# A change to a kernel

A Trainium2 kernel in raw Bass. Each change is traced through the code before it is run; then its result is given, and at the end why.

## The inputs

From the reference program:

~~~python
D_MODEL = 1024
BATCH = 1
SEQ = 128
DEPTH = 2
DEC_BATCH = 1
DEC_SEQ = 256
PAST_LEN = 128
GRID_W = 64
NA_HEADS = 8
NA_HEAD_DIM = 64
NA_WIDTH = NA_HEADS * NA_HEAD_DIM
WIN_R = 8
WIN_C = 16
NA_QB = WIN_C
NA_KBW = 2 * WIN_C
CTX_QBLOCK = 128
NEG_INF = -1e30
RET_HEADS = 4
RET_DK = 64
RET_DV = 128
RET_QK_WIDTH = RET_HEADS * RET_DK
RET_V_WIDTH = RET_HEADS * RET_DV
RET_CHUNK = 64
RET_GN_EPS = 1e-5
ROPE_BASE = 10000.0
RWKV_HEADS = 8
RWKV_N = 64
RWKV_WIDTH = RWKV_HEADS * RWKV_N
RWKV_LORA_W = 64
RWKV_LORA_A = 64
RWKV_LORA_G = 128
RWKV_DECAY_SCALE = 0.606531
RWKV_GN_EPS = 64e-5
RWKV_SIZES = (RWKV_WIDTH, RWKV_WIDTH, RWKV_WIDTH, RWKV_LORA_W, RWKV_LORA_W, RWKV_LORA_A, RWKV_LORA_A, RWKV_LORA_G)
RWKV_SHIFT_WIDTH = 3 * RWKV_WIDTH + 2 * RWKV_LORA_W + 2 * RWKV_LORA_A + RWKV_LORA_G
N_BRANCH = 3
BRANCH_WIDTH = 512
P_IN = 3 * NA_WIDTH + 2 * RET_QK_WIDTH + 2 * RET_V_WIDTH + RWKV_SHIFT_WIDTH + N_BRANCH * D_MODEL
PEER_HEADS = 8
PEER_NKEYS = 128
~~~

The reference program's inputs, by name, type and shape:

~~~text
x_prompt: float32 [1, 128, 1024]
x_sample: float32 [1, 256, 1024]
cache_na_k: float32 [1, 2, 8, 128, 64]
cache_na_v: float32 [1, 2, 8, 128, 64]
state_ret: float32 [1, 2, 2, 4, 64, 128]
state_rwkv: float32 [1, 2, 2, 8, 64, 64]
c: float32 [1, 1024]
c_ctx: float32 [1024]
w_mod: float32 [2, 1024, 6144]
b_mod: float32 [2, 6144]
w_in: float32 [2, 1024, 8064]
na_rpb: float32 [2, 8, 15, 31]
ret_decay_logit: float32 [2, 2, 4]
ret_gn_w: float32 [2, 512]
ret_gn_b: float32 [2, 512]
rwkv_mu: float32 [2, 1920]
rwkv_w0: float32 [2, 2, 512]
rwkv_w_up: float32 [2, 2, 64, 512]
rwkv_a0: float32 [2, 2, 512]
rwkv_a_up: float32 [2, 2, 64, 512]
rwkv_g_up: float32 [2, 128, 512]
rwkv_k_k: float32 [2, 512]
rwkv_k_a: float32 [2, 512]
rwkv_r_k: float32 [2, 8, 64]
rwkv_gn_w: float32 [2, 512]
rwkv_gn_b: float32 [2, 512]
w_br: float32 [2, 3, 512, 1024]
w_out: float32 [2, 1024, 1024]
ln_a_g: float32 [2, 1024]
ln_a_b: float32 [2, 1024]
ln_f_g: float32 [2, 1024]
ln_f_b: float32 [2, 1024]
peer_wq: float32 [2, 1024, 1024]
peer_keys: float32 [2, 8, 2, 128, 64]
peer_u: float32 [2, 16384, 1024]
peer_v: float32 [2, 16384, 1024]
~~~

## The kernel

This version passes the check below. Parts that the changes do not touch are left out, as marked.

~~~python
from contextlib import ExitStack
import numpy as np
import concourse.bass as bass
from concourse import mybir
ALU = mybir.AluOpType
ACT = mybir.ActivationFunctionType
F32 = mybir.dt.float32
U32 = mybir.dt.uint32
BF16 = mybir.dt.bfloat16
X_AXIS = mybir.AxisListType.X
P = 128
D = 1024
KT = D // P
DEPTH = 2
NT = 3
T = NT * P
NSEQ = 2
# ... lines 18 to 29 left out
ALPHA = float((2 * DEPTH) ** 0.25)
# ... lines 31 to 41 left out
NPAR = sum(n for _, n in PARAMS)
PAR = {}
for _name, _n in PARAMS:
    PAR[_name] = sum(n for m, n in PARAMS[:[x for x, _ in PARAMS].index(_name)])
def shape_constants():
# ... lines 47 to 92 left out
    where, cols, n = {}, [], 0
    for k, v in parts.items():
        cols.append(np.asarray(v, np.float32))
        where[k] = slice(n, n + v.shape[1])
        n += v.shape[1]
    return np.ascontiguousarray(np.concatenate(cols, 1)), where
CONSTS, WHERE = shape_constants()
TILES = {"p": 1, "s": 2}
FIRST = {"p": 0, "s": 1}
def per_mix(tag):
    nt = TILES[tag]
# ... lines 104 to 120 left out
                       ("rw_Tc", 10), ("rw_XYp", 10), ("rw_rhs", 1), ("rw_rhsc", 1), ("rw_alpha", 2), ("rw_alphac", 2),
                       ("rw_o", 1), ("rw_S", 1)):
        n[name] = each * steps
    for name in ("gate_spread", "gate_set"):
        n[name] = 4
    for name in ("gate_mm", "gate_act", "branch_mm", "branch_dve"):
        n[name] = 24
    for name in ("out_mm", "row_T"):
        n[name] = 2 * nt
    n["hrow"] = 2
    n.update({"merged": 8, "ln_in": 32, "x_mid": nt, "keys_in": 16, "query_mm": 8, "query_act": 8, "score_mm": 16,
              "score_act": 16})
    units = len(UNITS[tag])
    rows = P * nt
    n.update({"chosen": units, "final_tops": units, "final_exp": units, "u_used": rows, "v_used": rows, "strip": rows // 4 * s,
              "row_gelu": rows // GROUP, "row_w": rows // GROUP, "no_T": 4 * nt * s, "w_T": 4 * nt * s,
              "peer_res": 2 * nt, "lnf_in": 32, "x_done": nt})
    return n
GROUP = 16
UNITS = {"p": [(0, 0, 2), (0, 2, 2), (0, 4, 4)], "s": [(0, 0, 2), (0, 2, 2), (0, 4, 4), (1, 0, 4), (1, 4, 4)]}
# ... lines 141 to 147 stand in the diff
FIRST_STAYS = {m: m == ("s", 0) for m in MIXES}
NARROW = {m: m == ("p", 1) for m in MIXES}
N_MOD = 12 * DEPTH
MOD_STEPS = N_MOD + 2
RIDE = {"m": {"norm": (0, 5, 1), "proj": (5, 5, 39), "ret": (5, 11, 2), "prep": (11, 14, 3), "scan": (14, 26, 12),
              "gate": (26, 26, 24), "branch": (26, 26, 12), "out": (26, 26, 8), "query": (26, 26, 16)},
        "s": {"norm": (-9, -9, 1), "proj": (-9, 50, 39), "ret": (50, 56, 2), "prep": (56, 59, 3), "scan": (59, 84, 24),
              "gate": (84, 114, 24), "branch": (114, 124, 12), "out": (124, 130, 8), "query": (130, 158, 16)},
        "p": {"norm": (0, 8, 1), "proj": (8, 130, 39), "ret": (130, 146, 2), "prep": (146, 160, 3), "scan": (160, 206, 12),
              "gate": (206, 251, 24), "branch": (251, 273, 12), "out": (273, 288, 8), "query": (288, 318, 16)}}
def build(nc, a, out):
    y_prompt, y_sample, new_na_k, new_na_v, new_state_ret, new_state_rwkv = out
    ctx = ExitStack()
    with ctx:
        def sb(name, shape, dt=F32):
            return ctx.enter_context(nc.sbuf_tensor(name, shape, dt))
        sems = {}
        def sem(name):
            if name not in sems:
                sems[name] = ctx.enter_context(nc.semaphore(name))
            return sems[name]
        const = sb("const", [P, WHERE["reverse"].start])
        X = sb("X", [P, NT, D])
        hT = sb("hT", [P, KT, T])
        gate = sb("gate", [P, 2, NSEQ, D])
        lnp = sb("lnp", [P, 2, D])
        ring = sb("ring", [P, 2, RING])
        arena = sb("arena", [P, 28416])
# ... lines 176 to 182 left out
        pair = [ctx.enter_context(nc.psum_tensor(f"pair{i}", [P, D], F32)) for i in range(3)]
        ps = [v[:, 512 * c:512 * (c + 1)] for v in pair for c in range(2)]
        row_sum = ctx.enter_context(nc.psum_tensor("row_sum", [P, D], F32))
        ps += [row_sum[:, 0:512], row_sum[:, 512:D]]
        def K(name):
            return const[:, WHERE[name]]
        def area(at, n, **kw):
            v = arena[:, at:at + n]
            return v.rearrange(kw.pop("r"), **kw) if kw else v
# ... lines 192 to 196 left out
        def linker(eng, key):
            def link(ins):
                chain[key] += 1
                ins.then_inc(sem(key + "_chain"), 1)
                eng.wait_ge(sem(key + "_chain"), chain[key])
            return link
        turns = {"square_ready": 0, "root_ready": 0, "row_square": 0, "row_root": 0}
        def rsqrt(dve, link, ins, v, eps, op, asked="square_ready", given="root_ready"):
# ... lines 205 to 213 left out
        def dve_layer_norm(dve, link, dst, src, st=None, **kw):
            st = stat if st is None else st
# ... lines 216 to 219 left out
            rsqrt(dve, link, nc.vector.bn_aggr(st[:, 12:14], st[:, 0:12]), st[:, 13:14], EPS, ALU.add, **kw)
# ... lines 221 to 227 left out
        for tag_, l_ in MIXES[1:]:
            SEQ += [(tag_, l_, c) for c in range(23)]
        SLOT = [n % 4 if n < WIDE else n % 2 for n in range(len(SEQ))]
        TURN = [SLOT[:n].count(SLOT[n]) for n in range(len(SEQ))]
        LAST_IN = [max([m for m in range(n) if SLOT[m] == SLOT[n]], default=None) for n in range(len(SEQ))]
        CHUNK_NO = {e: n for n, e in enumerate(SEQ)}
        def chunk_source(kind, l, c):
# ... lines 235 to 244 left out
            if c < 3:
                return a["w_br"][l, c].rearrange("(k p) n -> p k n", p=P), 4, D
# ... lines 247 to 250 left out
        def slot(n, k, w):
            room = ring[:, SLOT[n], :] if SLOT[n] < 2 else area(14208 + RING * (SLOT[n] - 2), RING)
            return room[:, 0:k * w].rearrange("p (k n) -> p k n", k=k)
        def chunk_here(eng, kind, l, c):
            n = CHUNK_NO[kind, l, c]
            eng.wait_ge(sem(f"chunk_in{SLOT[n]}"), 16 * (TURN[n] + 1))
            _, k, w = chunk_source(kind, l, c)
            return slot(n, k, w)
        def chunk_released(eng, n):
            kind, l, c = SEQ[n]
            if kind == "mod":
                eng.wait_ge(sem("mod_mm"), 12 * l + c + 1)
            elif c < 10:
                eng.wait_ge(sem("proj"), before(kind, l, "proj") + min(4 * c + 4, NZ))
            elif c < 16:
                eng.wait_ge(sem("gate_mm"), before(kind, l, "gate_mm") + 4 * (c - 10) + 4)
            elif c < 19:
                eng.wait_ge(sem("branch_mm"), before(kind, l, "branch_mm") + 8 * (c - 16) + 8)
            elif c < 21:
                eng.wait_ge(sem("out_mm"), before(kind, l, "out_mm") + 2 * TILES[kind] + c - 20)
            else:
                eng.wait_ge(sem("query_mm"), before(kind, l, "query_mm") + 4 * (c - 21) + 4)
        STAGE = 14208 + 2 * RING
        crow = area(STAGE, 128)
        prow = area(STAGE + 128, 256, r="p (l n) -> p l n", l=DEPTH)
        biasT = area(STAGE + 384, 96, r="p (l z) -> p l z", l=DEPTH)
        sil_tmp = area(STAGE + 480, 32)
        silT = area(STAGE + 512, 256, r="p (k m) -> p k m", m=32)
        mrow = area(STAGE + 768, 1024, r="p (b n) -> p b n", b=2)
# ... lines 280 to 312 left out
        def dve_par(dve, l):
            dve.wait_ge(sem("par_T"), l + 1)
            nc.vector.tensor_copy(pars[:, l, :], ps[4 + l][:, 0:NPAR])
            for z, n, one in ((0, 8, 0.0), (8, 8, 1.0), (16, 16, 0.0), (32, 8, 1.0), (40, 8, 0.0)):
                ins = nc.vector.tensor_scalar(biasT[:, l, z:z + n], ps[4 + l][:, NPAR + z:NPAR + z + n], one, None, ALU.add)
# ... lines 318 to 363 left out
        def dve_mod(dve):
            def out(g):
                l, c = divmod(g, 12)
                dve.wait_ge(sem("mod_spread"), g + 1)
                nc.vector.tensor_tensor(modT[:, l, 4 * c:4 * c + 4, :],
                                        mod_bank(g)[:, 0:8].rearrange("p (z s) -> p z s", s=2),
                                        biasT[:, l, 4 * c:4 * c + 4].rearrange("p (z o) -> p z o", o=1)
                                        .to_broadcast([P, 4, 2]), ALU.add).then_inc(sem("mod_out"), 1)
# ... lines 372 to 390 left out
        def mix(tag, l, pump):
            nt = TILES[tag]
            t0 = FIRST[tag]
            sample = tag == "s"
            seq = t0
            T = P * nt
            STEP = 2 * nt
            NCH = 2 * nt
            tokens = slice(P * t0, P * t0 + T)
            nth = 2 * l + t0
            par = pars[:, l, :]
            def consts_here(eng):
                if nth == 0:
                    eng.wait_ge(sem("const_rest"), 16)
            def at(name, n):
                return before(tag, l, name) + n
            def mix_before(eng):
                if nth:
                    eng.wait_ge(sem("hrow"), at("hrow", 0))
            ZT = arena[:, 0:NZ * T].rearrange("p (z t) -> p z t", t=T)
            oT = arena[:, NZ * T:(NZ + 12) * T].rearrange("p (b z t) -> p b z t", b=3, t=T)
            TMP = (NZ + 12) * T
            XN = TMP
            def xnorm(t):
                return area(XN + D * t, D)
# ... lines 416 to 418 left out
            def first_rows_done(eng):
                if narrow:
                    eng.wait_ge(sem("u_used"), before("s", 0, "u_used") + P)
            def dve_norm_tile(dve, link, k, t):
                dve_layer_norm(dve, link, xnorm(t), X[:, t0 + t, :]).then_inc(sem("normed"), 1)
# ... lines 424 to 444 left out
            def act_norm(act, k):
# ... lines 446 to 449 left out
                def evict(t):
                    for hh in range(2):
                        q = 2 * t + hh
                        act.wait_ge(sem("norm_T"), at("norm_T", 2 * nt * k + q + 1))
                        for i in range(4):
                            kk = 4 * hh + i
                            j = 24 * k
                            ins = nc.scalar.activation(hT[:, kk, P * (t0 + t):P * (t0 + t + 1)],
                                                       norm_bank(k, q)[:, P * i:P * (i + 1)],
                                                       ACT.Identity, bias=modT[:, l, j + kk, seq:seq + 1],
                                                       scale=modT[:, l, j + 8 + kk, seq:seq + 1])
# ... lines 461 to 476 left out
            def z_out_wait(eng, z):
                eng.wait_ge(sem("z_dve" if z % 2 else "z_act"), at("z_dve" if z % 2 else "z_act", z // 2 + 1))
            def pe_proj(pe):
# ... lines 480 to 482 left out
                for z in range(NZ):
# ... lines 484 to 493 left out
                    for k in range(KT):
                        ins = nc.tensor.matmul(z_bank(z), w[:, k, P * j:P * (j + 1)], hT[:, k, tokens],
# ... lines 496 to 499 left out
                    elif z >= NA_TILES:
                        pe_na_step(pe, z - NA_TILES)
            def act_proj(act):
                consts_here(act)
                for z in range(NZ):
# ... lines 505 to 510 left out
                    elif z >= NA_TILES:
# ... lines 512 to 528 left out
            NB = TMP
            if sample:
                bias = area(NB, 4096, r="p (u k) -> p u k", u=16)
                ckin = area(NB + 4096, 512)
                cvin = area(NB + 4608, 512)
                ckT = area(NB + 5120, 512, r="p (z t) -> p z t", z=4)
                reverse = area(NB + 8192, P)
                NV = NB + 5632
                ktok0 = None
            else:
                NV = NB + 512
                ktok0 = area(NB, 512)
                bias = ckin = cvin = ckT = reverse = None
            vtok = area(NV, 512 * nt, r="p (t f) -> p t f", t=nt)
            SW = 384 if sample else P
            Sx = [area(NV + 512 * nt + b * SW, SW) for b in range(2)]
            PT = [area(NV + 512 * nt + (2 + b) * SW, SW).rearrange("p (j q) -> p j q", q=P) for b in range(2)]
            NU = HN * nt
            NJ = SW // P
            def pe_bias(pe, part):
# ... lines 549 to 551 left out
                for i in range(4):
                    col = NB + 512 * (4 * part + i)
                    ins = nc.tensor.matmul(ps[i][:, :], reverse, arena[:, col:col + 512], start=True, stop=True)
                ins.then_inc(sem("bias_turned"), 1)
            def dve_bias(dve, part):
                dve.wait_ge(sem("bias_turned"), at("bias_turned", part + 1))
                for i in range(4):
                    col = NB + 512 * (4 * part + i)
                    ins = nc.vector.tensor_tensor(arena[:, col:col + 512].rearrange("p (a b) -> p a b", b=GRID_W),
                                                  ps[i][:, :].rearrange("p (a b) -> p a b", b=GRID_W),
                                                  K("window").rearrange("p (o b) -> p o b", o=1).to_broadcast([P, 8, GRID_W]),
                                                  ALU.add)
                ins.then_inc(sem("bias_ready"), 1)
            def z_ready(eng, tiles=NZ):
                eng.wait_ge(sem("z_act"), at("z_act", (tiles + 1) // 2))
                eng.wait_ge(sem("z_dve"), at("z_dve", tiles // 2))
# ... lines 568 to 619 left out
            def pe_na_turn(pe, m):
                if 0 <= m < NU:
# ... lines 622 to 624 left out
                    elif m >= 2:
# ... lines 626 to 630 left out
            def pe_na_step(pe, n):
# ... lines 632 to 649 left out
                if m >= 0:
# ... lines 651 to 655 left out
                    cols = slice(64 * h, 64 * h + 64)
                    if sample:
                        for j, v in enumerate((vtok[:, 0, cols], vtok[:, 1, cols], cvin[:, cols])):
                            ins = nc.tensor.matmul(dst, v, PT[m % 2][:, j, :], start=(j == 0), stop=(j == 2))
                    else:
                        ins = nc.tensor.matmul(dst, vtok[:, 0, cols], PT[m % 2][:, 0, :], start=True, stop=True)
# ... lines 662 to 689 left out
            def dve_na_step(dve, link, n):
                if n == 0 and sample:
                    dve.wait_ge(sem("bias_ready"), at("bias_ready", 2))
                if n < NU:
# ... lines 694 to 699 left out
                    if sample:
                        nc.vector.scalar_tensor_tensor(s[:, 0:256], bank[:, 0:256], DH ** -0.5, bias[:, 2 * h + t, :],
                                                       ALU.mult, ALU.add)
# ... lines 703 to 716 left out
            r_vtok = area(RA, 512 * nt, r="p (t f) -> p t f", t=nt)
            RB = RA + 512 * nt
            r_mask = area(RB, 512 * NM, r="p (h k i) -> p h k i", h=4, k=NM)
            RC = RB + 512 * NM
            r_on = area(RC, 512 * nt, r="p (t f) -> p t f", t=nt)
            RD = RC + 512 * nt
            r_sig = area(RD, 4 * T)
            RE = RD + 4 * T
            r_att = arena[:, 0:1024 * nt * nt // 2] if sample else arena[:, 0:512]
            if sample:
                r_qdec = area(RE, 1024, r="p (d z i) -> p d z i", d=2, z=2)
                r_s0 = area(RE + 1024, 512, r="p (z d v) -> p z d v", z=2, d=2)
                r_ktok = r_kleft = r_sout = None
            else:
                r_ktok = area(RE, 256)
                r_kleft = area(RE + 256, 512, r="p (d h k) -> p d h k", d=2, h=4)
                r_sout = arena[:, 512:1536]
                r_qdec = r_s0 = None
            r_tmp = arena[:, 2048:3072]
# ... lines 736 to 762 left out
            def pe_ret(pe):
# ... lines 764 to 793 left out
                if sample:
                    pe.wait_ge(sem("ret_qdec"), at("ret_qdec", 1))
                    pe.wait_ge(sem("ret_in"), at("ret_in", 64))
                    for t in range(nt):
                        bank = ps[4 + t]
                        i = P * t
                        for h in range(RH):
# ... lines 801 to 803 left out
                            for j in range(2):
                                col = 512 * h + 256 * j + i
                                nc.tensor.matmul(dst, r_att[:, col:col + P], r_vtok[:, j, v], start=(j == 0), stop=False)
# ... lines 807 to 883 left out
            def dve_ret(dve, link):
# ... lines 885 to 888 left out
                if sample:
# ... lines 890 to 897 left out
                    link(nc.vector.tensor_tensor(qk, qk, rt, ALU.add))
# ... lines 899 to 907 left out
                link(nc.vector.tensor_tensor(r_mask[:, :, 0, :], r_mask[:, :, 0, :], last, ALU.add))
# ... lines 909 to 938 left out
                for t in range(nt):
# ... lines 940 to 946 left out
                    rsqrt(dve, link, ins, stat[:, 32:40].rearrange("p (h s) -> p h s", s=2)[:, :, 1], EPS, ALU.add)
# ... lines 948 to 955 left out
            ZW = T * 4
            def tiles4(col):
                return arena[:, col:col + ZW].rearrange("p (z t) -> p z t", t=T)
            w_QR = [arena[:, col:col + 2 * ZW].rearrange("p (x z t) -> p x z t", x=2, t=T) for col in (0, TMP)]
# ... lines 960 to 971 left out
            FIT = 16 * T // 512
            def unit(i):
                if i >= 12:
                    col = TMP + 5 * ZW + 512 * (i - 12)
                elif i < FIT:
                    col = 4 * ZW + 512 * i
                else:
                    col = TMP + 5 * ZW + 1024 + 512 * (i - FIT)
                return arena[:, col:col + 512]
# ... lines 981 to 983 left out
            w_Oc = arena[:, TMP + 4 * ZW:TMP + 5 * ZW].rearrange("p (c x) -> p c x", c=NCH)
            w_Og = arena[:, TMP + 4 * ZW:TMP + 5 * ZW].rearrange("p (g v) -> p g v", v=64)
            w_sq = arena[:, 4 * ZW:5 * ZW].rearrange("p (g v) -> p g v", v=64)
# ... lines 987 to 1003 left out
            def dve_shift(dve, link, z):
                z_out_wait(dve, z)
                v = ZT[:, z, :]
                link(nc.vector.tensor_tensor(shift[:, 1:T - 1], v[:, 0:T - 2], v[:, 2:T], ALU.add))
# ... lines 1008 to 1011 left out
                nc.vector.scalar_tensor_tensor(v, shift, pcol("rwkv_mu", z - R_RW), v, ALU.mult, ALU.add)\
# ... lines 1013 to 1100 left out
            def pe_rwkv_step(pe, s, chunks):
# ... lines 1102 to 1116 left out
                def v_at(d, z, rows):
                    col = 256 * (1 - d if swapped else d) + 64 * z
                    return V[rows, col:col + 64]
# ... lines 1120 to 1142 left out
                                                                     start=True, stop=True), (d,)).then_inc(sem("rw_T"), 1)
# ... lines 1144 to 1147 left out
                        pe.wait_ge(sem("rw_Tc"), at("rw_Tc", later(s, j, d)))
# ... lines 1149 to 1217 left out
                            act.wait_ge(sem("rw_T"), at("rw_T", level(s, j, d)))
                            nc.scalar.activation(u_T[:, g], ps[(5, 3)[d]][:, g], ACT.Copy).then_inc(sem("rw_Tc"), 1)
# ... lines 1220 to 1241 left out
            def dve_rwkv(dve, link):
# ... lines 1243 to 1252 left out
                for d in range(2):
# ... lines 1254 to 1256 left out
                    for z in range(4):
                        ins = nc.vector.tensor_tensor_scan(w_L[:, z, :], K("carry")[:, 0:T], w_LW[:, z, :], 0.0,
                                                           ALU.mult, ALU.add)
# ... lines 1260 to 1262 left out
                    else:
# ... lines 1264 to 1267 left out
                        nc.vector.tensor_tensor(w_LW, w_L, w_LW, ALU.add).then_inc(sem("rw_L"), 1)
                    nc.vector.tensor_tensor(w_B[d], w_kk, w_E, ALU.mult)
                    for z in range(4):
                        ins = nc.vector.tensor_scalar(w_K[d][:, z, :], w_E[:, z, :], -1.0, pcol("rwkv_k_a", z),
                                                      ALU.add, ALU.mult)
                    link(ins)
                    link(nc.vector.scalar_tensor_tensor(flat(w_K[d]), flat(w_K[d]), 1.0, flat(k_), ALU.add, ALU.mult))
# ... lines 1275 to 1295 left out
                link(nc.vector.tensor_reduce(w_tot, w_Og, X_AXIS, ALU.add))
# ... lines 1297 to 1299 left out
                link(nc.vector.tensor_reduce(w_tot, w_sq, X_AXIS, ALU.add))
                rsqrt(dve, link, nc.vector.tensor_scalar(w_tot, w_tot, 1.0 / C, None, ALU.mult), w_tot, RWKV_EPS, ALU.add)
# ... lines 1302 to 1308 left out
                link(nc.vector.tensor_tensor(w_E, w_E, w_N, ALU.add))
# ... lines 1310 to 1313 left out
            def dve_rwkv_step(dve, link, s, chunks):
# ... lines 1315 to 1321 left out
                    nc.vector.tensor_tensor(part(u_G, d), scores(2 + d, 0), both("before", d), ALU.mult)
# ... lines 1323 to 1336 left out
                for j in range(LEVELS):
# ... lines 1338 to 1340 left out
                        dve.wait_ge(sem("rw_T"), at("rw_T", level(s, j - 1, 1)))
                    if j < LEVELS - 1:
                        masked(j + 1)
                    for d in range(2):
                        def bank(col, d=d):
                            return ps[d][:, col:col + 256].rearrange("p (z t) -> p z t", z=4)
# ... lines 1347 to 1349 left out
                            dve.wait_ge(sem("rw_T"), at("rw_T", level(s, 0, d)))
# ... lines 1351 to 1361 left out
                for d in range(2):
                    o = w_Oc[:, chunks[d], :]
                    link(nc.vector.tensor_tensor(o, o, ps[4][:, 256 * d:256 * (d + 1)], ALU.add))
                dve.wait_ge(sem("rw_S"), at("rw_S", s + 1))
                link(nc.vector.tensor_tensor(u_X, u_S, ps[5][:, :], ALU.add))
# ... lines 1367 to 1371 left out
            g_T = arena[:, 0:24 * T].rearrange("p (z t) -> p z t", t=T)
            merged = arena[:, 24 * T:32 * T].rearrange("p (z t) -> p z t", t=T)
            m_tmp = [arena[:, TMP + T * b:TMP + T * (b + 1)] for b in range(2)]
            res_tmp = [arena[:, TMP + 2048 + 512 * b:TMP + 2048 + 512 * (b + 1)] for b in range(2)]
            OUT_BANK = (0, 1, 4, 5)
            def spread_gate(pe, i):
# ... lines 1378 to 1380 left out
                for j in range(4):
                    z = (40 if w else 16) + 4 * c + j
                    ins = nc.tensor.matmul(ps[4 + i % 2][:, P * j:P * (j + 1)], modT[:, l, z, seq:seq + 1].to_broadcast([P, P]),
                                           ident, start=True, stop=True)
                ins.then_inc(sem("gate_spread"), 1)
            def set_gate(act, i):
                w, c = divmod(i, 2)
                act.wait_ge(sem("gate_spread"), at("gate_spread", i + 1))
                nc.scalar.activation(gate[:, w, seq, 512 * c:512 * (c + 1)], ps[4 + i % 2], ACT.Copy)\
                    .then_inc(sem("gate_set"), 1)
            def pe_merge(pe):
                for z in range(24):
                    pump("pe", "gate", z)
# ... lines 1394 to 1402 left out
                    for k in range(KT):
                        ins = nc.tensor.matmul(ps[z % 2][:, 0:T], w[:, k, P * (z % 4):P * (z % 4) + P], hT[:, k, tokens],
# ... lines 1405 to 1434 left out
            def act_merge(act):
# ... lines 1436 to 1440 left out
                for z in range(24):
                    pump("act", "gate", z)
# ... lines 1443 to 1447 left out
            def dve_merge(dve, link):
                for n in range(24):
# ... lines 1450 to 1459 left out
                    ins = nc.vector.tensor_tensor(merged[:, z, :], merged[:, z, :], m_tmp[n % 2], ALU.add)
# ... lines 1461 to 1464 left out
                for n in range(2 * nt):
# ... lines 1466 to 1469 left out
                    cols = slice(512 * c, 512 * (c + 1))
                    x = X[:, t0 + t, cols]
                    link(nc.vector.tensor_tensor(res_tmp[c], ps[OUT_BANK[n]][:, :], gate[:, 0, seq, cols], ALU.mult))
                    link(nc.vector.scalar_tensor_tensor(x, x, ALPHA, res_tmp[c], ALU.mult, ALU.add))
                    if c == 1:
                        v = X[:, t0 + t, :]
# ... lines 1476 to 1479 left out
                        nc.vector.tensor_tensor(v, v, lnp[:, 1, :], ALU.add).then_inc(sem("x_mid"), 1)
                        dve.wait_ge(sem("x_mid"), at("x_mid", t + 1))
                        dve_norm_tile(dve, link, 1, t)
            def pool_ln_rows(pool):
                pool.wait_ge(sem("rw_gate"), at("rw_gate", 1))
                pool.dma_start(lnp[:, 0, :], a["ln_a_g"][l:l + 1, :].to_broadcast([P, D])).then_inc(sem("ln_in"), 16)
                pool.dma_start(lnp[:, 1, :], a["ln_a_b"][l:l + 1, :].to_broadcast([P, D])).then_inc(sem("ln_in"), 16)
            q_T = arena[:, 0:8 * T].rearrange("p (h t) -> p h t", t=T)
            keys_in = arena[:, 8 * T:8 * T + 1024].rearrange("p (h x) -> p h x", h=PH)
            keys_T = arena[:, 8 * T + 1024:8 * T + 2048].rearrange("p (h k) -> p h k", h=PH)
# ... lines 1490 to 1494 left out
            def pe_select(pe):
# ... lines 1496 to 1501 left out
                def query(h):
# ... lines 1503 to 1506 left out
                    for k in range(KT):
                        ins = nc.tensor.matmul(ps[4 + h % 2][:, 0:T], w[:, k, P * (h % 4):P * (h % 4) + P], hT[:, k, tokens],
# ... lines 1509 to 1529 left out
                for t in reversed(range(nt)) if FIRST_STAYS[tag, l] else range(nt):
                    for hh in range(2):
# ... lines 1532 to 1535 left out
                        for i in range(4):
                            ins = nc.tensor.transpose(bank[:, P * i:P * (i + 1)],
                                                      hT[:, 4 * hh + i, P * (t0 + t):P * (t0 + t + 1)], ident)
                        ins.then_inc(sem("row_T"), 1)
            def act_select(act):
# ... lines 1541 to 1554 left out
                for hh in range(0 if ROWS_STAY[tag, l] else 2):
                    t = nt - 1
                    act.wait_ge(sem("row_T"), at("row_T", 2))
                    ins = nc.scalar.activation(hT[:, 4 * hh:4 * hh + 4, P * (t0 + t):P * (t0 + t + 1)],
# ... lines 1559 to 1585 left out
                act_norm(act, 0)
                act_proj(act)
                act_ret(act, link)
                act_rwkv(act, link)
                act_merge(act)
                act_norm(act, 1)
                act_select(act)
            def dve_mix(dve, link):
                dve_norm(dve, link)
                dve_proj(dve, link)
                dve_ret(dve, link)
                dve_rwkv(dve, link)
                dve_merge(dve, link)
            return {"pool": pool_mix, "pe": pe_mix, "act": act_mix, "dve": dve_mix}
        BASE = {"p": 21376, "s": 14208}
        SCORES = {"p": arena[:, 9984:12032].rearrange("p (h s t k) -> p h s t k", h=PH, s=2, t=1),
                  "s": arena[:, 9984:14080].rearrange("p (h s t k) -> p h s t k", h=PH, s=2, t=2)}
        NCAND = FULL * TOPK + TOPK - FULL
        UH = 4
        LOW = -3.0e38
# ... lines 1606 to 1618 stand in the diff
            def at(name, n):
                return before(tag, l, name) + n
            row_no, row_noT = ([arena[:, base + P * (i * nt + t):base + P * (i * nt + t + 1)].bitcast(U32)
                                for t in range(nt)] for i in (0, 4))
            row_f, row_dot, row_g = ([arena[:, base + P * (i * nt + t):base + P * (i * nt + t + 1)]
                                      for t in range(nt)] for i in (1, 2, 3))
            row_wT = row_f
# ... lines 1626 to 1632 stand in the diff
            def tile_rows_ready(eng, t):
                if stays or (first_stays and t == 0):
                    eng.wait_ge(sem("row_T"), at("row_T", 4 if first_stays else 2 * t + 2))
                else:
                    eng.wait_ge(sem("hrow"), at("hrow", 2))
            def tile_cols(v, t):
                return v[:, :, P * (t0 + t):P * (t0 + t + 1)]
            def split(v):
                return v.rearrange("p (k d) -> p k d", k=KT)
            ln_g = tile_cols(hT, 0)
            ln_b = split(gate[:, 0, 0, :]) if tag == "p" else tile_cols(hT, 1)
            if tag == "p":
                TOPS, CAND, EQ, TOP = 12032, 6400, 6944, 9216
            else:
# ... lines 1647 to 1653 stand in the diff
            top_i = arena[:, TOPS + 256 * nt:TOPS + 512 * nt].bitcast(U32).rearrange("p (t s h k) -> p t s h k", t=nt, s=2, h=PH)
            cand_all = arena[:, CAND:CAND + UH * NCAND].rearrange("p (h x) -> p h x", h=UH)
            eqs_all = [arena[:, EQ + 1024 * s:EQ + 1024 * (s + 1)] for s in range(2)]
            def tops(col, n, dt=F32):
                v = arena[:, TOP + col:TOP + col + n]
                return v if dt is F32 else v.bitcast(dt)
            tif_all = tops(0, 128).rearrange("p (s h k) -> p s h k", s=2, h=UH)
            fs_all = [tops(128 + 64 * b, 64).rearrange("p (h k) -> p h k", h=UH) for b in range(2)]
            fp_all = tops(256, 64, U32).rearrange("p (h k) -> p h k", h=UH)
            fi_all = tops(320, 128, U32).rearrange("p (s x) -> p s x", s=2)
            ff_all = tops(448, 128).rearrange("p (s x) -> p s x", s=2)
            tail_all = tops(576, 64)
            ij_all = tops(640, 128).rearrange("p (s x) -> p s x", s=2)
            def final(u):
                return fs_all[u % 2][:, 0:units[u][2], :]
            def top16(link, values, vals, idxs):
                n = len(values)
                for half in range(2):
                    for i in range(n):
                        ins = nc.vector.max(vals[i][:, 8 * half:8 * half + 8], values[i])
# ... lines 1674 to 1690 left out
            def pick(link, s, nh):
# ... lines 1692 to 1700 left out
                while n > 1:
                    link(nc.vector.tensor_tensor(e3[:, :, 0:n], e3[:, :, 0:n], e3[:, :, n:2 * n], ALU.add))
                    yield
                    n //= 2
                link(nc.vector.tensor_tensor(ij[:, s, :].rearrange("p (x o) -> p x o", o=1), e3[:, :, 0:1], e3[:, :, 1:2],
                                             ALU.add))
                yield
            def select_unit(dve, link, u):
# ... lines 1709 to 1720 left out
                nc.vector.tensor_tensor(
                    cand[:, :, 0:FULL * TOPK].rearrange("p h (a b) -> p h a b", a=FULL),
                    top_v[:, t, 0, hs, 0:FULL].rearrange("p h (a o) -> p h a o", o=1).to_broadcast([P, nh, FULL, TOPK]),
                    top_v[:, t, 1, hs, :].rearrange("p h (o b) -> p h o b", o=1).to_broadcast([P, nh, FULL, TOPK]), ALU.add)
                yield
                link(nc.vector.tensor_tensor(cand[:, :, FULL * TOPK:NCAND], top_v[:, t, 0, hs, FULL:TOPK],
                                             top_v[:, t, 1, hs, 0:1].to_broadcast([P, nh, TOPK - FULL]), ALU.add))
# ... lines 1728 to 1742 left out
                nc.vector.tensor_tensor(ff_[:, 0, :], ff_[:, 0, :], tail, ALU.add)
# ... lines 1744 to 1754 left out
                link(nc.vector.scalar_tensor_tensor(ij[:, 0, :], ij[:, 0, :], float(NKEYS), ij[:, 1, :], ALU.mult, ALU.add))
                yield
                nc.vector.tensor_scalar(row_no[t][:, TOPK * h0:TOPK * (h0 + nh)], ij[:, 0, :], float(l * NKEYS * NKEYS),
                                        None, ALU.add).then_inc(sem("chosen"), 1)
                dve.wait_ge(sem("chosen"), at("chosen", u + 1))
                yield
            def dve_softmax(dve, link, u):
                t, h0, nh = units[u]
                f = final(u)
                fsum = row_small[:, 0:nh]
                dve.wait_ge(sem("final_exp"), at("final_exp", u + 1))
                link(nc.vector.tensor_reduce(fsum, f, X_AXIS, ALU.add))
                link(nc.vector.reciprocal(fsum, fsum))
                link(nc.vector.tensor_tensor(row_g[t][:, TOPK * h0:TOPK * (h0 + nh)].rearrange("p (h k) -> p h k", h=nh), f,
                                             fsum.rearrange("p (h o) -> p h o", o=1).to_broadcast([P, nh, TOPK]), ALU.mult))
            def start_at(t, q):
                return P * t + 32 * q + 40 + 12 * t
            def strip_at(t, n):
                q, i = divmod(n, 8)
                return start_at(t, q) + 4 * i
            def token(m):
                q, n = divmod(m, 32)
                return 32 * q + 8 * (n % 4) + n // 4
            ON_DVE = tag == "p"
            def sum_at(t, m):
                return m + GROUP + 8 if ON_DVE else strip_at(t, m // 4) + m % 4 + 1
            END = sum_at(nt - 1, P - 1) + 4
# ... lines 1782 to 1793 stand in the diff
                _, which, t, k = FETCH[i]
                if which:
                    eng.wait_ge(sem("v_used"), at("v_used", P * t + k + 1))
                else:
                    eng.wait_ge(sem("u_used"), at("u_used", P * t + k + 1))
            def pool_rows(pool):
                for _ in range(LEAD[tag]):
# ... lines 1801 to 1807 stand in the diff
                                pool.wait_ge(sem("no_T"), at("no_T", 4 * t + k // 32 + 1))
                            offset = row_noT[t][:, token(k):token(k) + 1]
                        else:
# ... lines 1811 to 1823 stand in the diff
                        for dst, src in ((ln_g, "ln_f_g"), (ln_b, "ln_f_b")):
                            pool.dma_start(dst, a[src][l:l + 1, :].rearrange("o (k d) -> o k d", k=KT)
                                           .to_broadcast([P, KT, P])).then_inc(sem("lnf_in"), 16)
                    yield
            def dve_rows(dve, link):
                def weigh(c):
                    t, k = divmod(GROUP * c, P)
                    cols = slice(k, k + GROUP)
                    dve.wait_ge(sem("row_gelu"), at("row_gelu", c + 1))
                    nc.vector.tensor_tensor(row_dot[t][:, cols], row_dot[t][:, cols], row_g[t][:, cols], ALU.mult)\
                        .then_inc(sem("row_w"), 1)
                def residual(t):
                    dve.wait_ge(sem("v_used"), at("v_used", P * (t + 1)))
                    for c in range(2):
                        n = 2 * t + c
                        cols = slice(512 * c, 512 * (c + 1))
                        x = X[:, t0 + t, cols]
                        nc.vector.tensor_tensor(res_tmp[c], row_acc[c][:, :], gate[:, 1, seq, cols], ALU.mult)\
                            .then_inc(sem("peer_res"), 1)
                        dve.wait_ge(sem("peer_res"), at("peer_res", n + 1))
                        link(nc.vector.scalar_tensor_tensor(x, x, ALPHA, res_tmp[c], ALU.mult, ALU.add))
                ahead = select_unit(dve, link, 0)
                for _ in range(LEAD[tag]):
                    for _ in range(10):
                        next(ahead, None)
                    yield
                for _ in ahead:
                    pass
                u, ahead, pulls = 0, iter(()), 0
                for v in range(END):
                    if u + 1 < NUNIT and v == unit_by[u]:
                        span = unit_by[u + 1] - unit_by[u]
                        ahead = select_unit(dve, link, u + 1)
                        pulls = -(-(50 + 15 * units[u + 1][2]) // span)
                    for _ in range(pulls):
                        next(ahead, None)
                    if u + 1 < NUNIT and v == unit_by[u + 1] - 1:
                        for _ in ahead:
                            pass
                        u += 1
                    for x in range(NUNIT):
                        if v == unit_by[x] + 6:
                            dve_softmax(dve, link, x)
                    if v < NROW:
                        t, k = divmod(v, P)
# ... lines 1869 to 1871 left out
                        nc.vector.tensor_tensor_reduce(row, row, tile_rows(t), 1.0, 0.0, ALU.mult, ALU.add,
                                                       row_dot[t][:, k:k + 1]).then_inc(sem("u_used"), 1)
                    if v >= GROUP + 4 and v % GROUP == 4 and v // GROUP - 1 < NROW // GROUP:
                        weigh(v // GROUP - 1)
                    if ON_DVE and sum_at(0, 0) <= v <= sum_at(0, P - 1):
# ... lines 1877 to 1882 left out
                        else:
                            dve.wait_ge(sem("v_used"), at("v_used", k))
                            ins = nc.vector.scalar_tensor_tensor(row_sum[:, :], row, w, row_sum[:, :], ALU.mult, ALU.add)
                        ins.then_inc(sem("v_used"), 1)
                    for t in range(nt):
                        for n in range(0 if ON_DVE else 32):
                            if v == strip_at(t, n):
                                if 32 * t + n >= 2:
                                    dve.wait_ge(sem("v_used"), at("v_used", P * t + 4 * n - 4))
# ... lines 1892 to 1900 left out
                    if v == END - 1:
                        for t in range(nt):
                            row = X[:, t0 + t, :]
# ... lines 1904 to 1907 left out
                            nc.vector.tensor_tensor(split(row), split(row), ln_b, ALU.add).then_inc(sem("x_done"), 1)
                            dve.wait_ge(sem("x_done"), at("x_done", t + 1))
                    yield
            def act_rows(act):
                def quarter_turned(dst, src, q):
                    cols = slice(32 * q, 32 * q + 32)
                    for g in range(4):
                        for j in range(4):
                            ins = nc.scalar.activation(dst[32 * j:32 * j + 32, 32 * q + 8 * g:32 * q + 8 * g + 8],
                                                       src[32 * g:32 * g + 32, cols].rearrange("p (m j) -> p j m", j=4)[:, j, :],
# ... lines 1918 to 1921 left out
                for v in range(END):
# ... lines 1923 to 1931 left out
                    if v >= GROUP + 2 and v % GROUP == 2 and v // GROUP - 1 < NROW // GROUP:
                        c = v // GROUP - 1
                        t, k = divmod(GROUP * c, P)
                        cols = slice(k, k + GROUP)
                        act.wait_ge(sem("u_used"), at("u_used", GROUP * (c + 1)))
                        nc.scalar.activation(row_dot[t][:, cols], row_dot[t][:, cols], ACT.Gelu).then_inc(sem("row_gelu"), 1)
# ... lines 1938 to 1942 left out
                    if v == END - 1:
                        for t in range(nt):
                            act_root(act, row_stat[:, 13:14], "row_square", "row_root")
                    yield
            def sum_half(c, m, row):
                n, g = divmod(m, 4)
                return nc.tensor.matmul(row_acc[c][32 * g:32 * g + 32, :], strip[n % 2][:, g, :],
                                        row[:, 512 * c:512 * (c + 1)], start=(n == 0), stop=(n == 31),
                                        tile_position=(0, 32 * g))
            def pe_rows(pe):
                for _ in range(LEAD[tag]):
                    yield
                for v in range(END):
                    for t in range(nt):
                        for m in range(0 if ON_DVE else P + 1):
                            if v == (sum_at(t, m) if m < P else sum_at(t, P - 1) + 1):
                                if m == 0:
                                    pe.wait_ge(sem("peer_res"), at("peer_res", 2 * t))
                                if m < P:
                                    if m % 4 == 0:
# ... lines 1963 to 1974 stand in the diff
                    next(riding["rows"])
                    riding["at"] += 1
            def pump(who, stage, i):
                if who == key and riding["rows"] is not None:
                    first, last, n = RIDE[riding["tag"]][stage]
                    advance(first + (last - first) * (i + 1) // n)
            args = (eng,) if link is None else (eng, link)
            for tag, l in MIXES:
# ... lines 1983 to 1989 stand in the diff
            advance(riding["end"])
        @block.sync
        def _(sp):
            soon = WHERE["quarter"].stop
            sp.dma_start(const[:, 0:soon], a["consts"][:, 0:soon]).then_inc(sem("const_in"), 16)
            for n, (kind, l, c) in enumerate(SEQ):
                if n == 1:
                    sp.dma_start(X[:, 0, :], a["x_prompt"][0]).then_inc(sem("x_in_p"), 16)
                if n == 4:
                    sp.dma_start(const[:, soon:], a["consts"][:, soon:WHERE["reverse"].start]).then_inc(sem("const_rest"), 16)
                if n == 10:
                    sp.dma_start(X[:, 1:3, :], a["x_sample"][0].rearrange("(t p) d -> p t d", p=P)).then_inc(sem("x_in_s"), 16)
                if LAST_IN[n] is not None:
                    chunk_released(sp, LAST_IN[n])
                src, k, w = chunk_source(kind, l, c)
                sp.dma_start(slot(n, k, w), src).then_inc(sem(f"chunk_in{SLOT[n]}"), 16)
        @block.gpsimd
        def _(pool):
            pool.dma_start(crow[0:8, :], a["c_ctx"].rearrange("(k p) -> k p", p=P)).then_inc(sem("c_in"), 16)
            pool.dma_start(crow[8:16, :], a["c"][0].rearrange("(k p) -> k p", p=P)).then_inc(sem("c_in"), 16)
# ... lines 2010 to 2013 left out
            pool.dma_start(y_prompt[0], X[:, 0, :]).then_inc(sem("stored"), 16)
            pool.dma_start(y_sample[0].rearrange("(t p) d -> p t d", p=P), X[:, 1:3, :]).then_inc(sem("stored"), 16)
# ... lines 2016 to 2047 left out
~~~

## The check

Each version is built for the chip and then run in the instruction-level simulator with its race detector on. The run must end, and the outputs must be finite and agree with the reference within bounds. A version can fail by a data race, a semaphore race, a deadlock, NaN or inf, wrong values, a read of memory that it has not written, or a refusal by the build. The simulator fills memory that was never written with NaN and refuses most reads of bytes that still belong to an earlier tile.

## Change 1, to the kernel above

~~~diff
--- before.py
+++ after.py
@@ -141,7 +141,8 @@
 UNIT_AT = {k: [P * t + TOPK * h0 for t, h0, _ in v] for k, v in UNITS.items()}
 UNIT_BY = {("p", 0): [0, 12, 30], ("s", 0): [0, 16, 40, 70, 100], ("p", 1): [0, 12, 30], ("s", 1): [0, 30, 62, 122, 182]}
 LEAD = {"p": 9, "s": 0}
-ROWBUF = {("p", 0): 6, ("s", 0): 8, ("p", 1): 6, ("s", 1): 16}
+ROWBUF = {("p", 0): (6, 6), ("s", 0): (8, 13), ("p", 1): (6, 6), ("s", 1): (16, 16)}
+MORE_FROM = 108
 COUNT = {"p": per_mix("p"), "s": per_mix("s")}
 MIXES = [("p", 0), ("s", 0), ("p", 1), ("s", 1)]
 ROWS_STAY = {m: m == ("s", 1) for m in MIXES}
@@ -1606,13 +1607,12 @@
         u_rows = a["peer_u"].rearrange("l e d -> (l e) d")
         v_rows = a["peer_v"].rearrange("l e d -> (l e) d")
         row_acc = ps[6:8]
-        def experts(tag, l):
+        def experts(tag, l, fetched_before):
             nt = TILES[tag]
             t0 = FIRST[tag]
             seq = t0
             NROW = P * nt
-            NB = ROWBUF[tag, l]
-            OWN = ROWBUF[tag, 0]
+            OWN = 6 if tag == "p" else 8
             units, unit_at, unit_by = UNITS[tag], UNIT_AT[tag], UNIT_BY[tag, l]
             NUNIT = len(units)
             base = BASE[tag]
@@ -1626,7 +1626,11 @@
             STRIP = base + 5 * P * nt
             strip = [area(STRIP + P * b, P, r="p (g x) -> p g x", g=4) for b in range(2)]
             BUF = STRIP + 256
-            rowbuf = [arena[:, BUF + D * b:BUF + D * (b + 1)] if b < OWN else area(D * (b - OWN), D) for b in range(NB)]
+            if (tag, l) == ("s", 0):
+                extra = [BUF + OWN * D + D * b for b in range(4)] + [12032]
+            else:
+                extra = [D * b for b in range(8)]
+            rowbuf = [area(BUF + D * b, D) for b in range(OWN)] + [area(col, D) for col in extra]
             stays, first_stays = ROWS_STAY[tag, l], FIRST_STAYS[tag, l]
             def tile_rows(t):
                 return split(pair[1 - t][:, :]) if stays or (first_stays and t == 0) else tile_cols(hT, t)
@@ -1647,7 +1651,8 @@
                 TOPS = BUF + OWN * D
                 CAND, EQ, TOP = TOPS + 1024, TOPS + 1568, TOPS + 3616
                 assert TOP + 768 <= 28416
-            res_tmp = [(rowbuf[0] if tag == "p" else area(EQ, D))[:, 512 * c:512 * (c + 1)] for c in range(2)]
+            res_tmp = [(rowbuf[0] if tag == "p" else area(13056 if l == 0 else EQ, D))[:, 512 * c:512 * (c + 1)]
+                       for c in range(2)]
             row_max = row_small[:, 4:8]
             sc = SCORES[tag]
             top_v = arena[:, TOPS:TOPS + 256 * nt].rearrange("p (t s h k) -> p t s h k", t=nt, s=2, h=PH)
@@ -1782,12 +1787,22 @@
             FETCH = sorted([(P * t + k, 0, t, k) for t in range(nt) for k in range(P)] +
                            [(sum_at(t, m), 1, t, m) for t in range(nt) for m in range(P)])
             FETCH_NO = {f[1:]: i for i, f in enumerate(FETCH)}
-            def fetched_into(b):
-                return sum(len(range(b, 2 * P * TILES[m[0]], ROWBUF[m])) for m in MIXES[:nth_of(tag, l)] if b < ROWBUF[m])
+            few, many = ROWBUF[tag, l]
+            MORE = few * -(-sum(f[0] < MORE_FROM for f in FETCH) // few) if many > few else len(FETCH)
+            BUF_OF = [i % few if i < MORE else (few + i - MORE) % many for i in range(len(FETCH))]
+            LAST_OF = [max([j for j in range(max(0, i - many), i) if BUF_OF[j] == BUF_OF[i]], default=None)
+                       for i in range(len(FETCH))]
+            fetches = {b: BUF_OF.count(b) for b in range(many)}
+            earlier = {b: fetched_before.get(b, 0) for b in range(many)}
+            for b in range(many):
+                fetched_before[b] = earlier[b] + fetches[b]
+            def row_buf(which, t, k):
+                return rowbuf[BUF_OF[FETCH_NO[which, t, k]]]
             def row_here(eng, which, t, k):
                 i = FETCH_NO[which, t, k]
-                eng.wait_ge(sem(f"row_in{i % NB}"), 16 * (fetched_into(i % NB) + i // NB + 1))
-                return rowbuf[i % NB]
+                b = BUF_OF[i]
+                eng.wait_ge(sem(f"row_in{b}"), 16 * (earlier[b] + BUF_OF[:i].count(b) + 1))
+                return rowbuf[b]
             def free_at(i):
                 return FETCH[i][0] + (1 if FETCH[i][1] and not ON_DVE else 0)
             def row_used(eng, i):
@@ -1801,7 +1816,7 @@
                     yield
                 i = 0
                 for v in range(END):
-                    while i < len(FETCH) and (i < NB or free_at(i - NB) <= v):
+                    while i < len(FETCH) and (free_at(LAST_OF[i]) if LAST_OF[i] is not None else 0 if i < few else MORE_FROM) <= v:
                         _, which, t, k = FETCH[i]
                         if which and not ON_DVE:
                             if k % 32 == 0:
@@ -1811,13 +1826,15 @@
                             if which == 0 and P * t + k in unit_at:
                                 pool.wait_ge(sem("chosen"), at("chosen", unit_at.index(P * t + k) + 1))
                             offset = row_no[t][:, k:k + 1]
-                        if i >= NB:
-                            row_used(pool, i - NB)
+                        if LAST_OF[i] is not None:
+                            row_used(pool, LAST_OF[i])
+                        elif i >= few:
+                            pool.wait_ge(sem("u_used"), at("u_used", MORE_FROM))
                         elif i >= OWN:
                             tile_rows_ready(pool, nt - 1)
-                        pool.indirect_dma_start(rowbuf[i % NB], None, v_rows if which else u_rows,
+                        pool.indirect_dma_start(rowbuf[BUF_OF[i]], None, v_rows if which else u_rows,
                                                 bass.IndirectOffsetOnAxis(ap=offset, axis=0))\
-                            .then_inc(sem(f"row_in{i % NB}"), 16)
+                            .then_inc(sem(f"row_in{BUF_OF[i]}"), 16)
                         i += 1
                     if v == NROW + 2:
                         pool.wait_ge(sem("u_used"), at("u_used", NROW))
@@ -1963,12 +1980,13 @@
                                         pe.wait_ge(sem("strip"), at("strip", 32 * t + m // 4 + 1))
                                     sum_half(0, m, row_here(pe, 1, t, m))
                                 if m:
-                                    sum_half(1, m - 1, rowbuf[FETCH_NO[1, t, m - 1] % NB]).then_inc(sem("v_used"), 1)
+                                    sum_half(1, m - 1, row_buf(1, t, m - 1)).then_inc(sem("v_used"), 1)
                     yield
             return {"pool": pool_rows, "dve": dve_rows, "act": act_rows, "pe": pe_rows, "end": END}
         def nth_of(tag, l):
             return 2 * l + FIRST[tag]
         def program(key, eng, mods, link=None):
+            fetched_before = {}
             riding = {"rows": mods(eng), "at": 0, "end": MOD_STEPS, "tag": "m"}
             def advance(v):
                 while riding["at"] < min(v, riding["end"]):
@@ -1983,7 +2001,7 @@
                 run = mix(tag, l, pump)[key]
                 run(*(args if key in ("act", "dve") else (eng,)))
                 advance(riding["end"])
-                rows = experts(tag, l)
+                rows = experts(tag, l, fetched_before)
                 make = rows[key]
                 riding.update(rows=make(eng, link) if key == "dve" else make(eng), at=-LEAD[tag], end=rows["end"],
                               tag="s" if tag == "p" else "p")
~~~

### Trace

1. Hunks in order.
 - `ROWBUF` becomes (few, many) pairs. Only ("s",0) changes count, from 8 to (8, 13). `MORE_FROM = 108` is new.
 - `experts` takes a `fetched_before` dict. `OWN` is 6 for p and 8 for s.
 - `rowbuf` gets extra areas. For ("s",0) these are four from `BUF + OWN * D` and one at 12032.
 - `res_tmp` for ("s",0) moves from `EQ` to arena 13056..14080.
 - `MORE`, `BUF_OF`, `LAST_OF`, `earlier` and `row_buf` replace the modulo arithmetic for buffers and the `row_in{b}` counts.
 - The Pool loop uses `LAST_OF`, with a new wait `u_used >= MORE_FROM` for the first use of an extra.
 - PE takes the buffer of token m-1 through `row_buf`. `program` makes one dict per engine and passes it on.

2. Addresses for tag s. `BASE` 14208, STRIP = 14208 + 1280 = 15488, BUF = 15744. Own buffers fill 15744..23936. The ("s",0) extras are 23936, 24960, 25984 and 27008 (to 28032), then 12032..13056. All lie inside the 28416 columns. For p, BUF = 21376 + 640 + 256 = 22272, and six buffers end at 28416. No access leaves the arena.

3. The schedule of ("s",0). u fetches with time below 108 number 108. v fetches follow `sum_at(0, m)` = `strip_at + m%4 + 1`: m 0..31 give 41..72, m 32..63 give 73..104, and m 64, 65, 66 give 105..107, so 67. The sum is 175, and MORE = 8*22 = 176. Fetch 176 takes buffer 8, 180 takes 12, 181 takes 0, and 188 takes 7. `LAST_OF[181]` searches 168..180 and finds 168 (168 % 8 = 0); 188 finds 175; 189 finds 176. 176..180 find None. Each reuse names the true last holder.

4. Can the wait `u_used >= 108` deadlock? It needs the u fetches of columns k = 0..107, all with time below 108, so index below 175. They are issued before fetch 176 in the same Pool loop. No cycle appears here.

5. Semaphore counts. Each engine's `program` owns a dict, and `experts` is called once per mix in `MIXES` order, so `earlier[b]` agrees between engines. The wait is 16*(earlier + `BUF_OF[:i].count(b)` + 1), with the next fetch into b behind `row_used` of the previous holder. Each in-flight buffer has its own semaphore, as the Trainium skill's DMA page asks. For ("s",1), MORE = len(FETCH), so BUF_OF is i % 16 and LAST_OF is i - 16, and `elif i >= OWN` still guards 8..15. The counts hold.

6. Are the four upper extras free at 108? They cover TOPS 23936, CAND 24960, EQ 25504 and most of TOP 27552. Unit 4 of selection is drained at v = `unit_by[4] - 1` = 99, and its softmax runs at 100 + 6 = 106, with every instruction linked and `final_exp` awaited. The increment bringing `u_used` to 108 belongs to v = 107, later on the same engine and after those linked waits. `res_tmp` no longer lies at EQ for l = 0. These four are ordered.

7. The fifth extra, 12032..13056, and `res_tmp`, 13056..14080, lie in the tail of the s scores, 9984..14080. The same wait orders them after the score reads of selection. But they lie below 14208, unlike every buffer that ("s",0) rows used late before. What else lives below 14208 then? `riding.update(... tag="s" if tag == "p" else "p")` shows that ("s",0) rows ride along mix ("p",1).

8. Footprint of mix ("p",1), with T = 128. P_IN less the gate columns is 4992, so NZ = 39. TMP = 51*128 = 6528. The norm and attention scratch reach NV + 512 + 512 = 8064. The merge's `res_tmp` ends at TMP + 3072 = 9600. Those miss 12032.

9. The RWKV scratch is different. ZW = 512 and FIT = 16*128/512 = 4. `unit(i)` for i in 4..11 is `TMP + 5 * ZW + 1024 + 512 * (i - FIT)` = 10112 + 512*(i - 4):
 - unit 7: 11648..12160
 - unit 8: 12160..12672
 - unit 9: 12672..13184
 - unit 10: 13184..13696
 - unit 11: 13696..14208
 Units 12 and 13 would be at 9088 and 9600. So units 7, 8, 9 overlap buffer 12, and 9, 10, 11 overlap `res_tmp`.

10. Are units 7..11 really in use? The lines assigning names to units are left out. The printed function has a separate branch for i >= 12, and unit 11 ends exactly at 14208, the value of `BASE["s"]` and the start of the ring's wide slots. That points to the whole range 0..11 being occupied, and nothing in `unit` depends on `narrow`.

11. Do the times overlap? `RIDE["p"]["scan"]` is (160, 206, 12). The s rows last until END: start_at(1,3) = 128 + 96 + 40 + 12 = 276, strip_at(1,31) = 304, sum_at = 308, END = 312. Buffer 12 is fetched at i = 180, 193, 206 and so on; at about two fetches per v that is roughly every six or seven steps, so several fall within 160..206.

12. Is there a wait between them? Pool's fetch into buffer 12 waits for `row_used` of fetch i - 13, and initially `u_used >= 108`. Neither concerns the scan. Printed `first_rows_done` waits for `u_used` at 128, which lets the mix go on while the second tile's rows still run. On the other side, the mix's printed scan waits (`rw_T`, `rw_Tc`, `rw_S`) name no `v_used`. So a Pool DMA of 1024 columns and ACT or PE accesses to units 7, 8, 9 are unordered. The engines are independent, and the architecture page of the Trainium skill says unsynchronised access to the same memory is a real hazard.

13. `res_tmp`: the last sum of tile 0 is at sum_at(0,127) = 164 + 4 = 168, so residual(0) falls shortly after, within 160..206. It writes 13056..14080 on DVE in the middle of the scan. Live scan data could be overwritten, which would make values wrong.

14. Remaining places. PE's `row_buf(1, t, m - 1)` reads the buffer already awaited for m - 1, and `v_used` rises only after that second matmul. `row_acc` banks are unchanged.

15. Ranking. The fetch tables, the counts and the four upper extras close. The block 12032..14080 does not, because mix ("p",1) scans there while ("s",0) rows still fetch and reduce. The unordered DMA write against scan scratch would be reported as a race before wrong outputs are compared. The reservation is the left-out list of unit names. Forecast: a data race.

Verdict before the run: it fails with a data race (chance of passing: 17 in 100).

### Result

The version failed with a data race.

~~~text
RaceCondition: Single-core race (core 0)
WRITE(arena) without proper synchronization with prior op WRITE(arena) that updates row_in12 to 160, but this WRITE only waited on row_in12 >= 144. The prior op is SDMA packets on SWDGE queue 0 (qPoolDynamic) engines 0,1,2,3,4,5,6,7,8,9,10,11,12,13,14,15 (#665 on engine 0).
Prior Instruction I-2625 :  PL DMACopy out=[dt.float32@arena_set+12032:[[28416, 128], [1, 1024]]] in=[dt.float32@in_peer_u_set:[[1024, 32768], [1, 1024]], dt.uint32@arena_set+14377:[[28416, 128], [1, 1]], R[Pool_last_index_2623]] queue=qPoolDynamic mode=Copy oob_is_err=True cce_op=AluOpType.bypass single_packet=False ant_dge_precooked=False  update:S[row_in12]+=16
Current Instruction I-20667 : ACT Activation wait:S[rw_T]>=76 out=[dt.float32@arena_set+11904:[[28416, 128], [1, 256]]] in=[dt.float32@pair1_set+768:[[1024, 128], [1, 256]], 0, 1, 0] func=ActivationFunctionType.Copy  update:S[rw_Tc]++1
~~~

## Trying a fix

Steps 9, 11 and 12 found it. The ACT copy writes 11904..12160, in unit 7, against the `row_in12` fetch at 12032 that brings the count to 160; ACT was ordered only after 144. Step 13's `res_tmp` shares the slip. Both need columns above 14208, leaving room for three extras.

~~~diff
--- before.py
+++ after.py
@@ -142,5 +142,5 @@
 UNIT_BY = {("p", 0): [0, 12, 30], ("s", 0): [0, 16, 40, 70, 100], ("p", 1): [0, 12, 30], ("s", 1): [0, 30, 62, 122, 182]}
 LEAD = {"p": 9, "s": 0}
-ROWBUF = {("p", 0): (6, 6), ("s", 0): (8, 13), ("p", 1): (6, 6), ("s", 1): (16, 16)}
+ROWBUF = {("p", 0): (6, 6), ("s", 0): (8, 11), ("p", 1): (6, 6), ("s", 1): (16, 16)}
 MORE_FROM = 108
 COUNT = {"p": per_mix("p"), "s": per_mix("s")}
@@ -1628,5 +1628,5 @@
             BUF = STRIP + 256
             if (tag, l) == ("s", 0):
-                extra = [BUF + OWN * D + D * b for b in range(4)] + [12032]
+                extra = [BUF + OWN * D + D * b for b in range(3)]
             else:
                 extra = [D * b for b in range(8)]
@@ -1652,5 +1652,5 @@
                 CAND, EQ, TOP = TOPS + 1024, TOPS + 1568, TOPS + 3616
                 assert TOP + 768 <= 28416
-            res_tmp = [(rowbuf[0] if tag == "p" else area(13056 if l == 0 else EQ, D))[:, 512 * c:512 * (c + 1)]
+            res_tmp = [(rowbuf[0] if tag == "p" else area(BUF + (OWN + 3) * D if l == 0 else EQ, D))[:, 512 * c:512 * (c + 1)]
                        for c in range(2)]
             row_max = row_small[:, 4:8]
~~~

The extras fill 23936..27008 and `res_tmp` 27008..28032, inside 28416 and clear of the scan units. Fetches 176 to 178 wait for `u_used` at 108, after the last softmax; fetch 179 reuses the buffer of 168, inside the eleven-entry search. Residual writes follow the selection on DVE. The remaining risk is a left-out use of the upper columns in mix ("p", 1), or an order fault hidden by the first race; both look less likely than a pass. Chance of passing: 85 in 100.

The patched version passed the check.

The pass fits a cure of both overlaps: buffers and scratch now end at 28032, clear of the scan. The patched version was not run on a chip. It gives up two of the five added buffers, so the prefetch is shallower than planned. The `res_tmp` hunk was not tested alone, and the scan's use of its old columns rests on left-out lines. "Both need columns above 14208" holds at most inside `arena`.

## Why change 1 failed

The deciding rule is the message's, backed by the Trainium skill's architecture page: unsynchronised concurrent access to the same memory is a real hazard. Before the change ("s",0) had eight buffers, all from 15744 up, and its `res_tmp` at `EQ`, 25504, so the scan of mix ("p",1), which stays below 14208, met neither. A chip could lose a row or scan data too (not run).

The trace in hindsight. The forecast was right. Steps 7, 9 and 12 decided it.

Step 11's rate for buffer 12, "roughly every six or seven steps", misses one gap within 160..206, though its conclusion stands: tile 0's v fetches end at 168 and tile 1's start at 181, so fetches 297 and 310 are due at v = 169 and 181, twelve apart.

Step 7's "The same wait orders them" is not what `res_tmp` rests on: `u_used` at 108 is a wait of Pool, while the residual writes on DVE follow the score reads and their linked waits in DVE's own program.

Step 10 guessed, from left-out names, that the units are in use; the ACT write settles it for unit 7 only. Step 13's second fault, `res_tmp` at 13056..14080, also rests on left-out lines and the message does not name it; it is likely. The patched version lacks it: the scratch is at 27008..28032.

To carry over. When a row buffer or scratch area is placed in a region that looks free, list what the mix that runs beside those rows keeps at those columns under its own T, and find what orders the two.
